# A change to a kernel

A Trainium2 kernel in Tile. Each change is traced through the code before it is run; then its result is given, and at the end why.

## The inputs

From the reference program:

~~~python
D_MODEL = 1024
BATCH = 1
SEQ = 512
DEPTH = 2
HEAD_DIM = 64
NSA_HEADS = 8
NSA_KV_GROUPS = 1
NSA_HPG = NSA_HEADS // NSA_KV_GROUPS
SB_HEADS = 4
SB_HEAD_DIM = 128
ROPE_THETA = 500000.0
ROT_DIM = HEAD_DIM // 4
CMP_BLOCK = 32
CMP_STRIDE = 16
CMP_HIDDEN = 256
SEL_BLOCK = 64
SEL_TOP_N = 8
WINDOW = 512
Q_BLOCK = 128
D_FF = 4 * D_MODEL
RMS_EPS = 1e-6
NSA_W = NSA_HEADS * HEAD_DIM
KV_W = NSA_KV_GROUPS * HEAD_DIM
SB_W = SB_HEADS * SB_HEAD_DIM
IN_W = NSA_W + 6 * KV_W + 3 * NSA_HEADS + 3 * SB_W + 2 * D_MODEL
GRID_W = 64
CTX_LEN = 256
N_MIXERS = 2
D_FF_2 = 4 * D_MODEL
N_MOD = 6
NORM_EPS = 1e-6
MLA_HEADS = 8
MLA_NOPE = 128
MLA_ROPE = 64
MLA_V = 128
MLA_Q_RANK = 384
MLA_KV_RANK = 256
ROPE_BASE = 10000.0
GLA_HEADS = 4
GLA_DK = D_MODEL // 2 // GLA_HEADS
GLA_DV = D_MODEL // GLA_HEADS
GLA_GATE_RANK = 16
GLA_TAU = 16.0
GLA_CHUNK = 64
_drawn_inputs = setup_inputs
def setup_inputs(seed=0):
    out = dict(first_inputs(seed))
    for name, value in second_inputs(seed + 1).items():
        if name != "x":
            out[name + "_2"] = value
    return out
def setup_inputs(seed=0):
    import zlib
    import numpy as np
    out = dict(_drawn_inputs(seed))
    spreads = {}
    factors = {'ctx_2': 2.671,
     'norm_g_2': 5.792,
     'mla_g_q_2': 8.0,
     'mla_g_kv_2': 8.0,
     'gla_b_gate_2': 6.349,
     'gla_g_o_2': 8.0}
    for name, (base, spread) in spreads.items():
        noise = np.random.default_rng([zlib.crc32(name.encode()), seed]).standard_normal(out[name].shape)
        drawn = base * np.exp(spread * noise) if base else spread * noise
        out[name] = jnp.asarray(drawn.astype(out[name].dtype))
    for name, factor in factors.items():
        out[name] = (out[name] * factor).astype(out[name].dtype)
    return out
~~~

## The kernel

This version passes the check below. Parts that the changes do not touch are left out, as marked.

~~~python
import math
from contextlib import ExitStack
from fractions import Fraction
import numpy as np
import concourse.bass as bass
import concourse.tile as tile
from concourse import mybir
from concourse.masks import make_identity
F32 = mybir.dt.float32
F32R = mybir.dt.float32r
I32 = mybir.dt.int32
AF = mybir.ActivationFunctionType
# ... lines 13 to 23 left out
SQK = 12
# ... lines 25 to 35 left out
        self.sl = [slice(a, a + 256) for a in range(0, n, 256)]
        self.all = slice(0, n)
        self.x = self.y = self.ht = self.r = self.acc = None
        self.chain = {}
class Builder:
# ... lines 41 to 51 left out
        self.wp = pool("wp", 2)
# ... lines 53 to 56 left out
        self.mm = pool("mm", 2, space=PSUM)
        self.sp = pool("sp", 4, space=PSUM)
        self.tp = pool("tp", 2, space=PSUM)
    def t(self, pool, shape, dt=F32, tag=None, bufs=None):
        self.n += 1
        kw = {}
        if tag is not None:
            kw["tag"] = tag
        if bufs is not None:
            kw["bufs"] = bufs
        return pool.tile(shape, dt, name=f"{tag or 'c'}_{self.n}", **kw)
    def ps(self, shape=(P, 512), dt=F32, pool=None, tag="mm"):
# ... lines 69 to 91 left out
        S.chain[sl.start] = gen
# ... lines 93 to 99 left out
    def ready(self, S, sl, ahead=True):
# ... lines 101 to 112 left out
    def act(self, out, in_, func, **kw):
# ... lines 114 to 118 left out
        elif func in (AF.Exp, AF.Ln) and self.table is not None:
# ... lines 120 to 128 left out
    def split(self, x, h, l):
        i = self.nc.scalar.copy(h, x).ins
        self.nc.vector.tensor_tensor(l, x, h.bitcast(F32), op=ALU.subtract)
        return i
    def wload(self, ap, both=False, pool=None, raws=(), after=()):
# ... lines 134 to 139 left out
        for a, b in ((0, hk), (hk, kt)):
            if a < b:
# ... lines 142 to 150 left out
                for x in range(a, b, step):
# ... lines 152 to 156 left out
                    e.tensor_tensor(l[:, x:z], raw[:, x - a:z - a], h[:, x:z].bitcast(F32), op=ALU.subtract)
        return h, l
    def wload_turned(self, ap, w):
# ... lines 160 to 163 left out
        h, lo = (o.rearrange("p k (b a e) -> p k b a e", a=2, b=2) for o in w)
        for b in range(2):
            nc.scalar.copy(h[:, :, b], x[:, :, :, b])
            nc.gpsimd.tensor_tensor(lo[:, :, b], x[:, :, :, b], h[:, :, b].bitcast(F32), op=ALU.subtract)
    def mac3(self, ps, wh, wl, mh, ml, first, last):
        nc = self.nc
        nc.tensor.matmul(ps, wh, mh, start=first, stop=False)
        nc.tensor.matmul(ps, wl, mh, start=False, stop=False)
        nc.tensor.matmul(ps, wh, ml, start=False, stop=last)
# ... lines 173 to 175 left out
    def feat_steps(self, out, ht, w, ms, sl, pool=None):
        ps = (self.ps(pool=self.sp, tag="s") if pool else self.ps())[:ms.stop - ms.start, :sl.stop - sl.start]
        out.append(ps)
        kt = len(ht)
        for k in range(kt):
            h, lo = ht[k]
            self.mac3(ps, w[0][:, k, ms], w[1][:, k, ms], h[:, sl], lo[:, sl], k == 0, k == kt - 1)
            yield
    def tok_steps(self, out, ht, w, n, i, pool=None):
        nc = self.nc
        ps = (self.ps(pool=self.sp, tag="s") if pool else self.ps())[:, :n]
        out.append(ps)
        sl = slice(i * P, (i + 1) * P)
        kt = len(ht)
        for k in range(kt):
            h, lo = ht[k]
            nc.tensor.matmul(ps, h[:, sl], w[0][:, k, :n], start=k == 0, stop=False)
            nc.tensor.matmul(ps, h[:, sl], w[1][:, k, :n], start=False, stop=False)
            nc.tensor.matmul(ps, lo[:, sl], w[0][:, k, :n], start=False, stop=k == kt - 1)
# ... lines 195 to 207 left out
        self.act(r, ps, AF.Ln, scale=1.0 / dim, bias=self.eps)
# ... lines 209 to 211 left out
    def inv_rms_cols(self, acc, dim, col, ps=None):
        nc = self.nc
        ps = (self.ps(pool=self.sp, tag="s") if ps is None else ps)[:, :2]
# ... lines 215 to 217 left out
        self.act(col, ps, AF.Ln, scale=1.0 / dim, bias=self.eps)
# ... lines 219 to 221 left out
    def total(self, acc, ps=None, first=True, last=True):
        if ps is None:
            ps = self.ps(pool=self.sp, tag="s")[:, :acc.shape[-1]]
        self.nc.tensor.matmul(ps, self.ones, acc, start=first, stop=last)
# ... lines 226 to 232 left out
    def add_sq(self, acc, x, first, s=None, eng=None):
        nc = self.nc
        if first:
            nc.scalar.activation(acc, x, AF.Square)
        else:
            if s is None:
                s = self.t(self.rp, [P, 256], F32, tag="sq", bufs=1)[:, :x.shape[-1]]
            nc.scalar.activation(s, x, AF.Square)
# ... lines 241 to 251 left out
        S.ht = [self.hpair(S.n) for _ in range(KT)]
    def scratch(self, S, k, sl):
        if S.y is not None:
            return S.y[:, k, sl]
        return self.t(self.tmp, [P, 512], F32, tag="t")[:, :256]
    def sum_sq(self, S, k, sl, ps):
        q = self.scratch(S, k, sl)
        self.nc.scalar.activation(q, S.x[:, k, sl], AF.Square)
        return self.total(q, ps, k == 0, k == KT - 1)
    def prep_plain(self, S, sl, gs, steps):
        nc = self.nc
        ps = None
        for k in steps:
            h, lo = (p[:, sl] for p in S.ht[k])
            x, g = S.x[:, k, sl], gs[:, k:k + 1]
            nc.scalar.activation(h, x, AF.Copy, scale=g)
            nc.vector.scalar_tensor_tensor(lo, x, g, h.bitcast(F32), op0=ALU.mult, op1=ALU.subtract)
# ... lines 269 to 271 left out
    def prep_mod(self, S, sl, gs, sh, steps):
        nc = self.nc
        ps = None
# ... lines 275 to 279 left out
        for k in range(KT):
            h, lo = (p[:, sl] for p in S.ht[k])
# ... lines 282 to 284 left out
            nc.vector.scalar_tensor_tensor(lo, t, sh[:, k:k + 1], h.bitcast(F32), op0=ALU.add, op1=ALU.subtract)
            yield
    def r_cols(self, r, sl, rc, first=0):
# ... lines 288 to 310 left out
        ps = self.ps(pool=self.tp, tag="tp")
# ... lines 312 to 317 left out
        ps = self.ps(pool=self.tp, tag="tp")
# ... lines 319 to 350 left out
        nc.gpsimd.memset(self.visb, 0.0)
        nc.gpsimd.affine_select(out=self.visb, in_=self.visb, pattern=[[P, 4], [-16, 32]], base=-31,
                                channel_multiplier=1, compare_op=ALU.is_ge, fill=-1e30)
        self.vis = self.t(c, [P, 4, 32], F32, tag="vis")
        nc.gpsimd.memset(self.vis, 1.0)
        nc.gpsimd.affine_select(out=self.vis, in_=self.vis, pattern=[[P, 4], [-16, 32]], base=-31,
                                channel_multiplier=1, compare_op=ALU.is_ge, fill=0.0)
        with self.tc.tile_pool(name="vec", bufs=1, reuse_waits="tile") as vp:
            self.rope_tables(vp)
            v2 = self.t(vp, [P, P], F32, tag="v2")
            nc.gpsimd.memset(v2, 0.0)
            row = 0
            self.vrow = {}
            for name, pat in (("ada_b_2", "l (k p) -> (l k) p"), ("mla_g_q_2", "l (k p) -> (l k) p"),
                              ("mla_g_kv_2", "l (k p) -> (l k) p"), ("gla_g_o_2", "l (k p) -> (l k) p"),
                              ("c_2", "l (k p) -> (l k) p"), ("c_ctx_2", "(k p) -> k p")):
                v = self.i[name].rearrange(pat, p=P)
                nc.sync.dma_start(v2[row:row + v.shape[0]], v)
                self.vrow[name] = row
                row += v.shape[0]
            self.g2 = self.t(c, [P, P], F32, tag="g2")
            ps = self.ps(pool=self.tp, tag="tp")
            nc.tensor.transpose(ps[:, :P], v2, self.ident)
            nc.scalar.copy(self.g2, ps[:, :P])
            self.sc = self.t(c, [P, 2, 8], F32, tag="sc")
            e = self.t(vp, [P, 16], F32, tag="silu")
            r0 = self.vrow["c_2"]
            cc = self.g2[:, r0:r0 + 16]
            nc.vector.tensor_scalar(e, cc, -1.0, 80.0, op0=ALU.mult, op1=ALU.min)
            self.act(e, e, AF.Exp)
            nc.vector.tensor_scalar(e, e, 1.0, None, op0=ALU.add)
            nc.vector.reciprocal(e, e)
            nc.vector.tensor_tensor(self.sc.rearrange("p a k -> p (a k)"), cc, e, op=ALU.mult)
    def vcol(self, name, k):
        c = self.vrow[name] + k
        return self.g2[:, c:c + 1]
    def rope_tables(self, vp):
        nc = self.nc
        ang = self.t(vp, [P, 4, 8], F32, tag="ang")
        for j, f in enumerate(ROPE_FREQ):
            nc.vector.tensor_scalar(ang[:, :, j], self.pos, f, None, op0=ALU.mult)
        x = self.t(vp, [P, 3, 4, 8], F32, tag="x3")
        n2 = self.t(vp, [P, 4, 8], F32, tag="n2")
        n1 = self.t(vp, [P, 4, 8], F32, tag="n1")
        tt = self.t(vp, [P, 4, 8], F32, tag="tt")
        big = 1.5 * 2.0 ** 23
        ts, stt = nc.vector.tensor_scalar, nc.vector.scalar_tensor_tensor
        ts(n2, ang, 2.0 ** -20, big, op0=ALU.mult, op1=ALU.add)
        ts(n2, n2, -big, None, op0=ALU.add)
        stt(tt, n2, -(2.0 ** 20), ang, op0=ALU.mult, op1=ALU.add)
        ts(n1, tt, 2.0 ** -10, big, op0=ALU.mult, op1=ALU.add)
        ts(n1, n1, -big, None, op0=ALU.add)
        stt(x[:, 0], n1, -(2.0 ** 10), tt, op0=ALU.mult, op1=ALU.add)
        (a20, b20), (a10, b10) = C20, C10
        ts(x[:, 1], n1, a10, None, op0=ALU.mult)
        ts(x[:, 2], n2, a20, None, op0=ALU.mult)
        xf = x.rearrange("p a b c -> p (a b c)")
        kk = self.t(vp, [P, 96], F32, tag="kk")
        def reduce(v, k):
            ts(k, v, 1.0 / (2 * math.pi), big, op0=ALU.mult, op1=ALU.add)
            ts(k, k, -big, None, op0=ALU.add)
            for piece in TWO_PI:
                stt(v, k, -piece, v, op0=ALU.mult, op1=ALU.add)
        reduce(xf, kk)
        s = self.t(vp, [P, 32], F32, tag="s32")
        nc.vector.tensor_tensor(s, xf[:, 0:32], xf[:, 32:64], op=ALU.add)
        nc.vector.tensor_tensor(s, s, xf[:, 64:96], op=ALU.add)
        stt(s, n1.rearrange("p a b -> p (a b)"), b10, s, op0=ALU.mult, op1=ALU.add)
        stt(s, n2.rearrange("p a b -> p (a b)"), b20, s, op0=ALU.mult, op1=ALU.add)
        reduce(s, kk[:, :32])
        c2 = self.t(vp, [P, 32], F32, tag="c32")
        ts(c2, s, math.pi / 2, -2 * math.pi, op0=ALU.is_gt, op1=ALU.mult)
        stt(c2, s, math.pi / 2, c2, op0=ALU.add, op1=ALU.add)
        lim = 3.1415925
        ts(s, s, lim, -lim, op0=ALU.min, op1=ALU.max)
        ts(c2, c2, lim, -lim, op0=ALU.min, op1=ALU.max)
        self.cos = self.t(self.const, [P, 4, 8], F32, tag="cos")
        self.sin = self.t(self.const, [P, 4, 8], F32, tag="sin")
        self.act(self.sin.rearrange("p a b -> p (a b)"), s, AF.Sin)
        self.act(self.cos.rearrange("p a b -> p (a b)"), c2, AF.Sin)
# ... lines 431 to 449 stand in the diff
            y = S.y[:, m, sl]
            if c == 0:
                nc.scalar.copy(y, ps)
            else:
                nc.vector.tensor_tensor(y, y, ps, op=ALU.add)
            if last:
                self.add_sq(S.acc[:, sl], y, m == 0, None, nc.gpsimd if sl.start and m < KT - 1 else nc.vector)
        w = []
        for u in range(2):
            w.append(self.wload(wv[:, 4 * c:4 * c + 4, u * 512:(u + 1) * 512]))
            if not last:
                for m in range(4):
                    for S, ht in zip(streams, parts):
                        put(S, 4 * u + m, S.all, self.feat_major(ht, w[u], slice(m * P, (m + 1) * P), S.all, m % 2))
                        self.tick()
        if last:
            for S, ht in zip(streams, parts):
                for sl in S.sl:
                    end = tail(S, sl) if tail and sl is S.sl[-1] else None
                    for m in range(KT):
                        ms = slice((m % 4) * P, (m % 4 + 1) * P)
                        put(S, m, sl, self.feat_major(ht, w[m // 4], ms, sl))
                        if m:
                            self.tick(LAST_TICKS[self.stage])
                        if end:
                            next(end)
                    if end:
                        self.settle()
                    self.chain(S, sl, end or finish(S, sl))
    def out_proj(self, w, streams, parts, finish):
        nc = self.nc
        self.stage += 1
        wv = w.rearrange("(k p) n -> p k n", p=P)
        part = dict(zip(streams, parts))
        def group(S, sl, w, m):
            ps = self.feat_major(part[S], w, slice((m % 2) * P, (m % 2 + 1) * P), sl)
            n = sl.stop - sl.start
            nc.scalar.copy(S.y[:, m, sl], ps)
            self.add_sq(S.acc[:, sl], ps, m == 0, self.t(self.tmp, [P, 512], F32, tag="t")[:, :n],
                        nc.gpsimd if m < 4 or sl.start and m < KT - 1 else nc.vector)
        unit = lambda u: self.wload(wv[:, :, u * 256:(u + 1) * 256])
        for u in range(2):
            w = unit(u)
            for m in range(2 * u, 2 * u + 2):
                for S in streams:
                    group(S, S.all, w, m)
        w = [unit(2), unit(3)]
        for S in streams:
            for sl in S.sl:
                for m in range(4, KT):
                    group(S, sl, w[m // 2 - 2], m)
                    if m > 4:
                        self.tick(OUT_TICKS[self.stage])
                self.chain(S, sl, finish(S, sl))
    def out_proj_rest(self, w, S, G, finish):
        nc = self.nc
        self.stage += 1
        wv = w.rearrange("(k p) n -> p k n", p=P)
        wb = self.wload(wv[:, :, 768:1024])
        wa = self.wload(wv[:, 6:8, 0:768])
        for i, sl in enumerate(S.sl):
            for n, m in enumerate((6, 7, 0, 1, 2, 3, 4, 5)):
                y = S.y[:, m, sl]
                if m < 6:
                    ps = self.feat_major(G.parts[6:8], wa, slice(m * P, (m + 1) * P), sl)
                    nc.vector.tensor_tensor(y, ps, G.y[m][i], op=ALU.add)
                else:
                    ps = self.feat_major(G.parts, wb, slice((m - 6) * P, (m - 5) * P), sl)
                    nc.scalar.copy(y, ps)
                self.add_sq(S.acc[:, sl], y, n == 0, self.t(self.tmp, [P, 512], F32, tag="t")[:, :256],
                            nc.gpsimd if n < 4 else nc.vector)
                if n or i:
                    self.tick(OUT_TICKS[self.stage])
            self.chain(S, sl, finish(S, sl))
    def mlp(self, w1, w2, streams, pool, finish, bg=None, tail=None):
        v1 = w1.rearrange("(k p) n -> p k n", p=P)
        v2 = w2.rearrange("(k p) n -> p k n", p=P)
        hid = {}
        def first(c):
            for S in streams:
                nb = 16 if len(streams) == 1 else 12
                hid[c, S] = [(self.t(pool, [P, S.n], F32R, tag=f"hid{S.n}", bufs=nb),
                              self.t(pool, [P, S.n], F32R, tag=f"hid{S.n}", bufs=nb)) for _ in range(4)]
            w = []
            for u in range(2):
                if bg is not None:
                    next(bg, None)
                    next(bg, None)
                w.append(self.wload(v1[:, :, c * 512 + u * 256:c * 512 + (u + 1) * 256], c == 0 and self.stage < 3))
                if c:
                    for m in range(2):
                        for S in streams:
                            part(w, c, S, S.all, 2 * u + m)
            if c == 0:
                for S in streams:
                    for sl in S.sl:
                        self.ready(S, sl)
                        for m in range(4):
                            part(w, c, S, sl, m)
                            self.tick(FIRST_TICKS[self.stage])
# ... lines 550 to 556 stand in the diff
                first(c + 1)
            if bg is not None:
                for _ in range(BG):
                    next(bg, None)
            self.second(v2, c, c == 7, [hid.pop((c, S)) for S in streams], streams, finish, tail)
        if bg is not None:
            for _ in bg:
                pass
    def gn(self, blk, l, i):
        c = blk * 64 + (l * 4 + i) * 8
        return self.g1[:, c:c + 8]
    def load_x(self, S, pool):
        nc = self.nc
        xt = []
        for i in range(4):
            if i == 2:
                self.norm_vectors()
                self.first = self.first_w(0, 512)
            a = self.t(pool, [P, D], F32, tag="xt", bufs=4)
            nc.sync.dma_start(a, self.i["x"][0, i * P:(i + 1) * P, :])
            xt.append(a)
        def steps(sl):
            i0 = sl.start // P
            for k in range(0, KT, 2):
                ps = self.ps(pool=self.tp, tag="tp")
                for kk in range(2):
                    for i in range(2):
                        c = (2 * kk + i) * P
                        nc.tensor.transpose(ps[:, c:c + P], xt[i0 + i][:, (k + kk) * P:(k + kk + 1) * P], self.ident)
                e = nc.scalar.copy if k % 4 else nc.vector.tensor_copy
                e(S.x[:, k:k + 2, sl], ps.rearrange("p (k n) -> p k n", k=2))
                yield k
                yield k + 1
        return steps
    def rope(self, src, dst, i, nh, pool):
        nc = self.nc
        x = src[:, :, 0:16].rearrange("p h (b e) -> p h b e", b=2)
        o = dst[:, :, 0:16].rearrange("p h (b e) -> p h b e", b=2)
        cos = self.cos[:, i, :][:, None, :].to_broadcast([P, nh, 8])
        sin = self.sin[:, i, :][:, None, :].to_broadcast([P, nh, 8])
        a = self.t(pool, [P, nh, 2, 8], F32, tag="ropea")
        b = self.t(pool, [P, nh, 2, 8], F32, tag="ropeb")
        for q in range(2):
            nc.vector.tensor_tensor(a[:, :, q], x[:, :, q], cos, op=ALU.mult)
            nc.vector.tensor_tensor(b[:, :, q], x[:, :, 1 - q], sin, op=ALU.mult)
        nc.vector.tensor_tensor(o[:, :, 0], a[:, :, 0], b[:, :, 0], op=ALU.subtract)
        nc.vector.tensor_tensor(o[:, :, 1], a[:, :, 1], b[:, :, 1], op=ALU.add)
    def first_w(self, l, c):
        w_in = self.i["w_in"][l].rearrange("(k p) n -> p k n", p=P)
        return self.wload(w_in[:, :, c:c + 256], True)
    def nsa_keys(self, l, S, w_in, N, pool, kp, between):
        nc = self.nc
        w0 = self.first or self.first_w(l, 512)
        wq = None if self.first else self.first_w(l, 0)
        self.first = None
        N.kth = self.t(pool, [P, 2, 512], F32R, tag="kth", bufs=1)
        N.ktl = self.t(pool, [P, 2, 512], F32R, tag="ktl", bufs=1)
        N.vsp = self.t(pool, [P, 4, 2, 2, 64], F32R, tag="vsp", bufs=1)
        k2 = self.t(kp, [P, 512], F32, tag="k2", bufs=1)
        v2 = self.t(kp, [P, 512], F32, tag="v2", bufs=1)
        N.gates = self.t(pool, [P, 4, 24], F32, tag="gates", bufs=1)
        N.qf = [self.t(pool, [P, 512], F32, tag="qf", bufs=4) for _ in range(4)]
        rc8 = self.t(pool, [P, 4], F32, tag="rc8", bufs=1)
        rc = S.rc
        kvs = []
        N.next, N.raw = 2, [self.cmp_raw(l, N, n) for n in range(2)]
        def query(w, u, i):
            ps = self.tok_major(S.ht, w, 256, i, u == 0)
            N.last = [nc.scalar.activation(N.qf[i][:, u * 256:(u + 1) * 256], ps, AF.Copy, scale=rc8[:, i:i + 1]).ins]
        def turn_cmp(i):
            sl = slice(i * P, (i + 1) * P)
            pt = self.ps(pool=self.tp, tag="tp")
            nc.tensor.transpose(pt[:, :P], kvs[i][:, 0:P], self.ident)
            o = 1 if i == 0 else 0
            for q, dst in ((0, k2), (64, v2)):
                nc.scalar.copy(dst[0:64, sl], pt[q:q + 64, :P])
                nc.vector.tensor_copy(dst[64:128, i * P - 1 + o:(i + 1) * P - 1], pt[q:q + 64, o:P])
        def keys(i):
            kvf = kvs[i]
            kv4 = kvf[:, 128:384].rearrange("p (t x d) -> p t x d", t=2, x=2)
# ... lines 637 to 641 left out
            self.split(vv, N.vsp[:, i, :, 0], N.vsp[:, i, :, 1])
# ... lines 643 to 648 left out
        def turn_keys(i, kd):
# ... lines 650 to 653 left out
            self.split(pt[:, :256].rearrange("p (t q) -> p t q", t=2), N.kth[:, :, sl], N.ktl[:, :, sl])
        nc.vector.memset(k2[64:128, 511:512], 0.0)
        nc.vector.memset(v2[64:128, 511:512], 0.0)
        for sl in S.sl:
# ... lines 658 to 713 left out
        at = self.turn_blocks(uk, kp)
        ps = self.ps()
# ... lines 716 to 719 left out
        self.split(ps[:, :32], N.kch, N.kcl)
        at = self.turn_blocks(uv, kp)
        at4 = self.t(kp, [P, 2, 4, 32], F32, tag="at4", bufs=1)
        nc.vector.tensor_copy(at4, at[:, :, None, :].to_broadcast([P, 2, 4, 32]))
        ps = self.ps()
# ... lines 725 to 727 left out
        self.split(ps[:, :64], vc[:, 0], vc[:, 1])
# ... lines 729 to 755 left out
    def compress(self, l, kv, src, pet, pool, N):
# ... lines 757 to 764 left out
        self.split(a, st[:, :, 0], st[:, :, 1])
        ps = self.ps(pool=self.sp, tag="s")
# ... lines 767 to 789 left out
        at = self.t(pool, [P, 2, 32], F32, tag="cat", bufs=2)
# ... lines 791 to 795 left out
        tiles = {}
# ... lines 797 to 826 left out
    def q_turned(self, qf, pool, tag):
# ... lines 828 to 830 left out
        self.split(qv, hl[:, :, 0], hl[:, :, 1])
# ... lines 832 to 853 left out
    def nsa_cmp(self, i, N, T, pool):
        nc = self.nc
        ps = self.ps(pool=self.sp, tag="s")
# ... lines 857 to 864 left out
        nc.vector.tensor_tensor(sc, sc, st[:, 0][:, :, None].to_broadcast([P, 8, 32]), op=ALU.subtract)
# ... lines 866 to 878 left out
        self.split(pt[:, :256].rearrange("p (g q) -> p g q", g=2), T.pch, T.pcl)
# ... lines 880 to 912 left out
    def nsa_out(self, i, pr, pp, N, T, outs, pool):
# ... lines 914 to 920 left out
        def turn(j):
# ... lines 922 to 928 left out
            self.split(pt.rearrange("p (t q) -> p t q", t=2), th, tl)
# ... lines 930 to 946 left out
        sl = slice(i * P, (i + 1) * P)
        self.split(o, outs[pr][0][:, sl], outs[pr][1][:, sl])
    def stick_breaking(self, l, S, w_in, extra, before_out, pool):
# ... lines 950 to 954 left out
        def project(u):
            for q, (base, sc) in enumerate(((920, P ** -0.5), (920 + 512, 1.0))):
                w = self.wload(w_in[:, :, base + u * 256:base + (u + 1) * 256])
                for x in range(2):
# ... lines 959 to 963 left out
                    lo = self.t(pool, [P, 512], F32R, tag="sqk", bufs=SQK)
                    self.split(f, h, lo)
                    parts[q, 2 * u + x] = (h, lo)
        def values():
            for u in range(2):
                w = self.wload(w_in[:, :, c0 + u * 256:c0 + (u + 1) * 256])
                for i in range(4):
# ... lines 971 to 975 left out
                    self.split(f, svh[i][:, sl], svl[i][:, sl])
# ... lines 977 to 990 left out
    def sb_weights(self, heads, pool):
        nc = self.nc
        zs, sph, spl, at = {}, {}, {}, {}
        for h, q, k in heads:
            for j in (3, 2, 1, 0):
# ... lines 996 to 1008 left out
                self.split(e, sph[h, j], spl[h, j])
                zs[h, j] = z
                self.fill(2)
        for h, _, _ in heads:
            for j in (3, 2, 1, 0):
# ... lines 1014 to 1025 left out
                self.split(a, ah, al)
# ... lines 1027 to 1029 left out
    def sb_out(self, at, heads, svh, svl, pool):
        outs = []
        for h in heads:
# ... lines 1033 to 1037 left out
            self.ahead = [self.split(po, *outs[-1])]
# ... lines 1039 to 1050 left out
    def hybrid(self, l, S, xd):
# ... lines 1052 to 1080 left out
        with tc.tile_pool(name=f"mid{l}", bufs=1, reuse_waits="tile") as mp:
# ... lines 1082 to 1085 left out
            with tc.tile_pool(name=f"sb{l}", bufs=2, reuse_waits="tile") as pool:
# ... lines 1087 to 1089 left out
                for u, w in enumerate(ws):
                    for m in range(4):
# ... lines 1092 to 1104 left out
                        h, lo = self.hpair()
                        nc.scalar.activation(h, a, AF.Copy, scale=0.5)
                        nc.vector.scalar_tensor_tensor(lo, a, 0.5, h.bitcast(F32), op0=ALU.mult, op1=ALU.subtract)
                        mt.append((h, lo))
                self.reload()
        return mt
    def block1(self):
# ... lines 1112 to 1126 left out
        for sl in L.sl:
            self.chain(L, sl, to_hybrid(0, sl, steps(sl)))
        for l in range(2):
            mt = self.hybrid(l, L, xd[l])
            if l == 1:
                C = Stream(CTX)
# ... lines 1133 to 1164 left out
    def ada(self, l, pool):
# ... lines 1166 to 1172 left out
        def total(u, acc):
            for s, a in enumerate(acc):
                h = self.t(self.tmp, [P, 512], F32R, tag="t")
                lo = self.t(self.tmp, [P, 512], F32R, tag="t")
                self.split(a, h, lo)
                ps = self.ps(pool=self.tp, tag="tp")
                nc.tensor.matmul(ps[0:1], self.onesr[:, 0:1], h, start=True, stop=False)
                nc.tensor.matmul(ps[0:1], self.onesr[:, 0:1], lo, start=False, stop=True)
# ... lines 1181 to 1270 left out
    def mla(self, L, C):
        nc, tc = self.nc, self.tc
        od = self.dram.tile([8, P, CTX + SEQ], F32, name="mla_o")
        M = type("M", (), {})()
# ... lines 1275 to 1277 left out
        with ExitStack() as last:
# ... lines 1279 to 1307 left out
            def split_low(S, sl, name, gname, parts, n):
                for k in range(n):
                    c = raw[name, S][:, k, sl]
                    g = self.vcol(gname, k)
                    h, lo = (p[:, sl] for p in parts[S][k])
                    nc.scalar.activation(h, c, AF.Copy, scale=g)
                    nc.vector.scalar_tensor_tensor(lo, c, g, h.bitcast(F32), op0=ALU.mult, op1=ALU.subtract)
                    yield
            def low_rank_r(S, sl, name, dim, r, col, f):
                a = acc[name, S][:, sl]
                o = sl.start // P + (0 if S is C else 2)
# ... lines 1319 to 1322 left out
                if r is not None:
# ... lines 1324 to 1329 left out
            def rotary_key(S, sl, w):
                ps = self.feat_major(S.ht, w, slice(0, 64), sl)
                kr = self.t(rpool, [P, 256], F32, tag="krt", bufs=1)
                if S is C:
# ... lines 1334 to 1339 left out
                self.split(kr, M.kr[S][0][:, sl], M.kr[S][1][:, sl])
# ... lines 1341 to 1369 left out
    def mla_heads(self, M, L, C, od, enter):
# ... lines 1371 to 1395 left out
        def key(x, S, k):
# ... lines 1397 to 1401 left out
            self.split(f, *k[x, S])
# ... lines 1403 to 1408 left out
        def project(hp, pool):
# ... lines 1410 to 1412 left out
            def query(x, S):
# ... lines 1414 to 1416 left out
                self.split(out[0], *q[x, S])
            def rope(S):
# ... lines 1419 to 1421 left out
                if S is L:
# ... lines 1423 to 1425 left out
                for r, o in zip((slice(0, 64), slice(64, 128)), qr[S]):
                    nc.scalar.copy(o[r], src[r])
                    t = slice(64 - r.start, 128 - r.start)
                    nc.vector.tensor_tensor(o[t], src[r], o[r].bitcast(F32), op=ALU.subtract)
            def value(i):
# ... lines 1431 to 1435 left out
                for k in range(2):
                    h, lo = M.kv[S][k]
                    nc.tensor.matmul(p3, h[:, sl], wv[0][:, k], start=k == 0, stop=False)
                    nc.tensor.matmul(p3, h[:, sl], wv[1][:, k], start=False, stop=False)
                    nc.tensor.matmul(p3, lo[:, sl], wv[0][:, k], start=False, stop=k == 1)
                f = self.t(self.tmp, [P, 512], F32, tag="t")[:, :256]
                nc.scalar.activation(f, ps, AF.Copy, scale=M.kc[:, i:i + 1])
                self.split(f, vh[:, i].rearrange("p h d -> p (h d)"), vl[:, i].rearrange("p h d -> p (h d)"))
# ... lines 1444 to 1505 left out
    def mla_soft(self, S, sl, q, k, qr, x, M, L, C, pool):
        nc = self.nc
        keys = ((C, 0), (L, 1)) if S is L else ((C, 0),)
# ... lines 1509 to 1511 left out
        for i in range(2):
            c = sl.start // P + i
            qs = slice(c * P, (c + 1) * P)
            col = M.qc[:, (0 if S is C else 2) + c:(0 if S is C else 2) + c + 1]
# ... lines 1516 to 1527 left out
            if S is L:
# ... lines 1529 to 1534 left out
            if S is L:
# ... lines 1536 to 1540 left out
    def mla_out(self, h, S, sl, pb, head, L, C, od, pool, parts):
# ... lines 1542 to 1544 left out
        nk = (CTX + (SEQ if S is L else 0)) // P
        po = self.ps()[:, :256]
        def turn(j):
# ... lines 1548 to 1553 left out
            self.split(pt, th, tl)
# ... lines 1555 to 1566 left out
        if parts is not None:
            self.split(po, *(p[:, sl] for p in parts))
# ... lines 1569 to 1571 left out
        off = sl.start + (CTX if S is L else 0)
        nc.sync.dma_start(od[h, :, off:off + 256], o)
    def mixed_parts(self, od, n, off, ks=range(KT)):
        out = []
        for k in ks:
            t = self.t(self.tmp, [P, 512], F32, tag="t")[:, :n]
            self.nc.sync.dma_start(t, od[k, :, off:off + n])
            h, lo = self.hpair(n)
            self.split(t, h, lo)
            out.append((h, lo))
# ... lines 1582 to 1587 left out
    def gla_first(self, L, C):
# ... lines 1589 to 1597 left out
        nc.gpsimd.tensor_tensor(w1[1][:, :, :, 0:16], raw, w1[0][:, :, :, 0:16].bitcast(F32), op=ALU.subtract)
# ... lines 1599 to 1603 left out
    def gla(self, L, C, pool, late):
# ... lines 1605 to 1611 left out
        def low_rank(S, sl):
            z = G.z[S][:, sl]
            ps = self.feat_major(S.ht, w1, slice(0, 64), sl)
            for a in range(2):
                r, r2 = slice(32 * a, 32 * a + 16), slice(64 + 32 * a, 64 + 32 * a + 16)
                nc.scalar.copy(z[r], ps[r])
                nc.vector.tensor_tensor(z[r2], ps[r], z[r].bitcast(F32), op=ALU.subtract)
        def head(hd, dense):
# ... lines 1620 to 1623 left out
            def key(S, sl):
                out = []
                yield from self.feat_steps(out, S.ht, wkq, slice(0, P), sl)
                off = 0 if S is C else CTX
# ... lines 1628 to 1632 left out
            def value(i):
# ... lines 1634 to 1636 left out
                self.split(out[0], *J.v[i])
            if dense:
                wkq, wv = first_qk, first_v
                for S, sl in runs:
# ... lines 1641 to 1643 left out
                    if S is L:
                        yield from query(sl)
                    o = sl.start // P + (0 if S is C else 2)
# ... lines 1647 to 1700 left out
        nc.gpsimd.tensor_tensor(G.w2[1], w2r, G.w2[0].bitcast(F32), op=ALU.subtract)
# ... lines 1702 to 1717 left out
    def gla_head(self, hd, J, G, L, C, yd, pool):
# ... lines 1719 to 1723 left out
        def state(a, k, i, S):
# ... lines 1725 to 1728 left out
            if S is None:
# ... lines 1730 to 1734 left out
        def scaled(a, i, S):
            h = self.t(pool, [P, 256], F32R, tag="gsh", bufs=2)
            lo = self.t(pool, [P, 256], F32R, tag="gsl", bufs=2)
            col = ec[i][:, a, 0:1]
            nc.scalar.activation(h, S, AF.Copy, scale=col)
            nc.vector.scalar_tensor_tensor(lo, S, col, h.bitcast(F32), op0=ALU.mult, op1=ALU.subtract)
            return h, lo
        def gates(i, hd=hd):
# ... lines 1743 to 1754 left out
            nc.vector.scalar_tensor_tensor(e, pg, 0.0, e, op0=ALU.min, op1=ALU.subtract)
            gh = self.t(pool, [P, 2, P], F32R, tag="ggh", bufs=2)
            gl = self.t(pool, [P, 2, P], F32R, tag="ggl", bufs=2)
            self.split(e.rearrange("p (a n) -> p a n", a=2), gh, gl)
# ... lines 1759 to 1782 left out
        def turn(i):
# ... lines 1784 to 1787 left out
            if i >= 2:
                xs[i] = pair("gx", 2, (P, 2, P))
                self.split(x, *xs[i])
                qf[i], qb[i] = pair("gqf", 4), pair("gqb", 3)
                self.split(y[:, 0], *qf[i])
                self.split(y[:, 1], *qb[i])
            if i != 2:
                kb[i] = pair("gkb", 2)
                self.split(pt[:, P:2 * P], *kb[i])
            if i != 5:
                kf[i] = pair("gkf", 4)
                self.split(pt[:, 0:P], *kf[i])
        def inside(i):
# ... lines 1801 to 1814 left out
            self.split(m, *a)
# ... lines 1816 to 1823 left out
        S = Sf = None
# ... lines 1825 to 1846 left out
        S = Sf
        ys = {}
        def close(i):
# ... lines 1850 to 1856 left out
            nc.scalar.activation(y, o, AF.Square, accum_out=w)
# ... lines 1858 to 1862 left out
        def put(i):
            c = i - 2
            pt = self.ps(pool=self.tp, tag="tp")
            for x in range(2):
# ... lines 1867 to 1869 left out
                if hd == 3 and c % 2:
                    sl = slice((c - 1) * P, (c + 1) * P)
                    self.split(yt[x][:, sl], *(p[:, sl] for p in G.parts[6 + x]))
# ... lines 1873 to 1890 left out
    def block2(self, L, C, xld):
# ... lines 1892 to 1894 left out
        for l in range(2):
            streams = [L, C] if l == 0 else [L]
            self.leaving = ExitStack()
            xp = self.leaving.enter_context(tc.tile_pool(name=f"ffmx{l}", bufs=1, side="right", reuse_waits="tile"))
            with tc.tile_pool(name=f"ffmh{l}", bufs=1, reuse_waits="tile") as pool:
                for S, xd in zip(streams, (xld if l == 0 else xl1, self.xcd)):
# ... lines 1901 to 1904 left out
                def mid_step(S, sl):
                    m = self.mod[l, 0 if S is L else 1]
                    S.ht = parts[0 if S is L else 1]
                    return self.prep_mod(S, sl, m[:, 4], m[:, 3], self.residual(S, sl, m[:, 2]))
                def end_step(S, sl, l=l):
                    s = 0 if S is L else 1
                    steps = self.residual(S, sl, self.mod[l, s][:, 5])
                    if l == 0:
                        m = self.mod[1, s]
                        yield from self.prep_mod(S, sl, m[:, 1], m[:, 0], steps)
                        if S is L:
# ... lines 1916 to 1918 left out
                if l == 0:
                    self.out_proj(self.i["mla_w_o_2"][0], streams, parts, mid_step)
# ... lines 1921 to 1923 left out
                self.mlp(self.i["mlp_w1_2"][l], self.i["mlp_w2_2"][l], streams, pool, end_step, tail=tail)
# ... lines 1925 to 2046 left out
~~~

## The check

Each version is built for the chip and then run in the instruction-level simulator with its race detector on. The run must end, and the outputs must be finite and agree with the reference within bounds. A version can fail by a data race, a semaphore race, a deadlock, NaN or inf, wrong values, a read of memory that it has not written, or a refusal by the build. The simulator fills memory that was never written with NaN and refuses most reads of bytes that still belong to an earlier tile. Tile gives a tile its slot at its first write; tiles of one tag take their slots in the order in which the code first writes them, while other ready work may be reordered; a deadlock over slots is found when the kernel is built. The race detector takes semaphore waits and drains, with what follows from them, as order. Queue order serves between TensorE's matmuls and transposes, except in the row-tile case below; on another engine it does not order a compute instruction's write after an earlier compute instruction's read, whatever the distance. It also counts as data races, when nothing orders them, two engines on one PSUM bank and 32-partition quadrant, reads included; two matmuls from different row tiles of one tiling mode into one bank and quadrant; and two Pool instructions in which different Q7 cores both read or both write the same 16 partitions, the cores being counted from each operand's start partition. A wait on an engine's compute instruction covers its earlier compute instructions. Most reads of SBUF or PSUM bytes last written under another tensor's name are refused, padding included.

## Change 1, to the kernel above

~~~diff
--- before.py
+++ after.py
@@ -431,19 +431,16 @@
         self.reload()
         self.dump("cos", self.cos)
         self.dump("sin", self.sin)
-    def square_parts(self, ps, r, h, lo, quick):
+    def square_parts(self, ps, r, h, lo):
         nc = self.nc
         a = self.t(self.tmp, [P, 512], F32, tag="t")[:, :ps.shape[-1]]
         if r is not None:
             nc.vector.scalar_tensor_tensor(a, ps, 0.0, r, op0=ALU.max, op1=ALU.mult)
+            nc.scalar.activation(ps, a, AF.Square)
         else:
             nc.scalar.activation(a, ps, AF.Relu)
-        nc.scalar.activation(h, a, AF.Square)
-        if quick:
-            nc.scalar.activation(a, a, AF.Square)
-        else:
-            nc.vector.tensor_tensor(a, a, a, op=ALU.mult)
-        nc.vector.tensor_tensor(lo, a, h.bitcast(F32), op=ALU.subtract)
+            nc.vector.scalar_tensor_tensor(ps, ps, 0.0, a, op0=ALU.max, op1=ALU.mult)
+        self.split(ps, h, lo)
     def second(self, wv, c, last, parts, streams, finish, tail):
         nc = self.nc
         def put(S, m, sl, ps):
@@ -550,7 +547,7 @@
         def part(w, c, S, sl, m):
             ps = self.feat_major(S.ht, w[m // 2], slice((m % 2) * P, (m % 2 + 1) * P), sl, c == 0 and m % 2)
             h, lo = hid[c, S][m]
-            self.square_parts(ps, None if S.r is None else S.r[:, sl], h[:, sl], lo[:, sl], c == 0)
+            self.square_parts(ps, None if S.r is None else S.r[:, sl], h[:, sl], lo[:, sl])
         first(0)
         for c in range(8):
             if c < 7:
~~~

### Trace

1. The diff, hunk by hunk.
- Hunk 1, `square_parts`: the parameter `quick` goes. The square of the hidden activation is now written back into the PSUM tile `ps`. In the `r is not None` branch ScalarE writes it; in the other branch VectorE writes it in place. `self.split(ps, h, lo)` then forms both halves from `ps`. Touched: `a` (pool `tmp`, tag "t", [128, n] fp32), `ps` (pool `mm` or `sp`), `h`, `lo` (F32R tiles of tag `hid{S.n}`), `S.r`.
- Hunk 2, `part` inside `mlp`: the call drops the argument `c == 0`. No shape or index changes.

2. The signature. Hunk 2 passes four arguments, `ps`, the `r` slice, `h[:, sl]`, `lo[:, sl]`, which match the new definition. The only printed caller is `part`. Whether another caller sits in the omitted lines cannot be seen.

3. Where `ps` comes from. `part` calls `self.feat_major(S.ht, w[m // 2], ..., sl, c == 0 and m % 2)`. The body of `feat_major` is left out. The printed `feat_steps` takes a fresh tile, `(self.ps(pool=self.sp, tag="s") if pool else self.ps())[:ms.stop - ms.start, :sl.stop - sl.start]`, of default shape `(P, 512)` and dtype F32, which is one 2 KiB bank.
- c = 0: `sl` is 256 wide, so `ps` is [128, 256]. m = 0 and 2 use `mm`, m = 1 and 3 use `sp`.
- c = 1 to 7: `sl` is `S.all`, so `ps` is [128, 512] for L and [128, 256] for C, always from `mm` with 2 slots.

4. Branch `r is not None`, instruction by instruction.
- VectorE: `scalar_tensor_tensor(a, ps, 0.0, r, op0=ALU.max, op1=ALU.mult)` is unchanged and gives a = max(ps, 0)·r.
- ScalarE, new: `activation(ps, a, AF.Square)` reads SBUF `a` and writes PSUM `ps`.
Is a ScalarE write to PSUM legal? The Trainium skill, "PSUM — Partial Sum Buffer", allows ScalarE and VectorE to write PSUM in 4-byte dtypes, and lets VectorE take at most one tensor input from PSUM. `ps` is F32 and starts at column 0 of its bank, so the write qualifies.
Can the write overtake the VectorE read of `ps`? The Square reads `a`, which that same VectorE instruction writes. The wait on `a` is therefore a wait on the read of `ps` having finished. That one dependency closes both the write-after-read and the two-engines-on-one-bank question.

5. Branch `r is None`.
- ScalarE: `activation(a, ps, AF.Relu)`, unchanged.
- VectorE, new: `scalar_tensor_tensor(ps, ps, 0.0, a, op0=ALU.max, op1=ALU.mult)`.
Operands: one tensor input from PSUM (`ps`), one from SBUF (`a`), and an immediate scalar. The one-PSUM-input limit is met, since the output is not an input count. Only one input is in SBUF, so the start-partition rule for two SBUF inputs has nothing to compare.
In place: source and destination are the identical access pattern, element for element. With a PSUM operand the two-port modes, which split the pattern in halves, cannot engage.
Order: the instruction reads `a`, so it waits for the Relu, which is the earlier reader of the bank.
Value: max(ps, 0)·relu(ps) = relu(ps)², as the old `a·a` gave.

6. `self.split(ps, h, lo)`: `self.nc.scalar.copy(h, x)` then `tensor_tensor(l, x, h.bitcast(F32), op=ALU.subtract)`.
- The copy reads `ps` after the new write. In branch 4 writer and reader are both ScalarE; in branch 5 the writer is VectorE. In both, the read-after-write is on one tile that Tile tracks, and Tile emits the wait from the access history; no manual semaphore is involved.
- Do ScalarE and VectorE read the same bank at once? The subtract reads `h`, which the copy writes, so it starts after the copy has completed. The two reads of the bank are serial.
- The subtract has one PSUM input and one SBUF input, both from partition 0. The output `lo` is in SBUF.
- Who writes the bytes read? The matmuls wrote [128, n] under the name of `ps`; the new write covers the same [128, n]; the split reads the same [128, n]. For n = 256 columns 256 to 511 are never touched.

7. Values. Old: h = round(ScalarE Square(a)), lo = a² − h. New: p = a² in fp32 in PSUM, h = p rounded to F32R, lo = p − h. The sum h + lo equals p up to the rounding of `lo`. In branch 4, p comes from the ScalarE Square; the Trainium skill, "ScalarE: Activation LUTs", lists square under a 1 ULP budget and warns that budgets are stop criteria; at fp32 this is about 1e-7 relative. No new exp, log or division appears, and squares of finite activations stay finite.

8. Written-bits. Does the engine write disturb later accumulation? VectorE and ScalarE writes leave the bits alone. After the write no matmul adds to this tile: its group ended with `stop=last` at k = kt − 1. The next tile in the slot begins with `nc.tensor.matmul(ps, wh, mh, start=first, stop=False)` at k = 0, where `first` is true, so it clears the bits of the bank and overwrites the square left behind. Stale squares never enter a sum.

9. Slot lifetime of `ps`. It now lives until the subtract, three instructions longer. Run `first(1)` with one stream: u = 0, m = 0 takes `mm` slot A, m = 1 takes slot B, u = 1, m = 0 needs A again and waits for the subtract of the first part. What does that subtract need? A "t" slot for `a` (needed before the change too, while `ps` was held), and now slots for `h` and `lo` while `ps` is still held.

10. The `hid` slots. One stream: `nb = 16`, 8 tiles per c. Order is `first(0)`, `first(1)`, `second(0)`, `first(2)`, `second(1)`, through `first(7)`, `second(6)`, `second(7)`. hid[0] and hid[1] fill 16 slots. hid[2] needs those of hid[0], freed by `second(0)`, which is earlier in program order. The same holds for c = 4 and c = 7.
Two streams: `nb = 12` against 16 tiles. hid[1] would need four slots of hid[0] before `second(0)` is issued. This count disagrees with a passing kernel, so it is resolved here. In `block2`, `streams = [L, C]` at l = 0, tags `hid512` and `hid256`, 12 slots each, and each needs 8 + 8.

11. Resolving step 10. `first(1)` writes m = 0, 1 (4 tiles, total 12), then m = 2, 3 must wait for `second(0)` to release hid[0]. In `second(0)`, `for u in range(2)` reads all four pairs of hid[0] in every one of 8 output groups, so hid[0] is released only after its last group. Those groups use `feat_major(..., S.all, m % 2)`: even m takes `mm`, odd m takes `sp`.
Before the change, the m = 2 part released its bank after the first instruction wrote `a`; only the writes of `h` and `lo` waited, holding "t" slots. Tile could schedule `second(0)` ahead of them.

12. After the change, with two streams, c = 1, u = 1: part (L, m = 2) takes an `mm` slot and cannot release it until `h` and `lo` of hid[1, L][2] have slots. Part (C, m = 2) takes the other `mm` slot and waits likewise on `hid256`. Both slots of `mm = pool("mm", 2)` are held. `second(0)` group m = 0 needs an `mm` tile, and tiles of one tag are first written in code order, so it comes after all four u = 1 parts. Part (L, 3) already finds no slot. The cycle: hid slots wait on `second(0)`, `second(0)` waits on `mm`, `mm` waits on hid slots. In the old code the four parts passed through `mm`, parking four `a` tiles; the depth of `tmp` is left out.

13. Weighing. Operands, ordering and values in steps 4 to 8 close. The slot cycle of step 12 is certain on every schedule, arises in `block2` at l = 0, and is found at build, before any simulated access. The version is expected to fail by deadlock over the `mm` and `hid` slots.

Verdict before the run: it deadlocks (chance of passing: 6 in 100).

### Result

The version deadlocked.

~~~text
DeadlockException: Deadlock detected!
Tile wh_3933_21947 (needed by I-21951, InstTensorCopy from kernel.py::153) is waiting for a slot of tag 'wh' of pool 'wp' (bufs=2); all of that tag's slots are held by wh_3909_21695, wh_3921_21825.
Tile wraw_3964_22091 (needed by I-22092, InstDMACopy from kernel.py::148) is waiting for a slot of tag 'wraw' of pool 'wp' (bufs=3); all of that tag's slots are held by wraw_3935_21949, wraw_3936_21953, wraw_3963_22087.
Tile hid512_3885_21553 (needed by I-21733, InstTensorCopy from kernel.py::130) is waiting for a slot of tag 'hid512' of pool 'ffmh0' (bufs=12); all of that tag's slots are held by hid512_3825_21038, hid512_3826_21039, hid512_3827_21040, hid512_3828_21041, hid512_3829_21042, hid512_3830_21043, hid512_3831_21044, hid512_3832_21045, hid512_3881_21549, hid512_3882_21550, hid512_3883_21551, hid512_3884_21552.
Tile mm_3917_21765 (needed by I-21766, InstMatmult from kernel.py::170) is waiting for a slot of tag 'mm' of pool 'mm' (bufs=2); all of that tag's slots are held by mm_3913_21705, mm_3915_21735.
Tile hid256_3893_21561 (needed by I-21763, InstTensorCopy from kernel.py::130) is waiting for a slot of tag 'hid256' of pool 'ffmh0' (bufs=12); all of that tag's slots are held by hid256_3833_21046, hid256_3834_21047, hid256_3835_21048, hid256_3836_21049, hid256_3837_21050, hid256_3838_21051, hid256_3839_21052, hid256_3840_21053, hid256_3889_21557, hid256_3890_21558, hid256_3891_21559, hid256_3892_21560.
If the tiles on a line above must be live at the same time, raise bufs= for their tag or give some of them another tag.
  line 2040, in kernel: with tile.TileContext(nc) as tc, ExitStack() as ctx:
~~~

## Trying a fix

Step 12 found it. mm_3913 and mm_3915 are held while their splits wait for hid512_3885 and hid256_3893; mm_3917 is the third part. Slots of hid512_3825 to 3832 and hid256_3833 to 3840 need `second(0)`, so with two streams it must precede `first(1)`.

~~~diff
--- before.py
+++ after.py
@@ -551,5 +551,5 @@
         first(0)
         for c in range(8):
-            if c < 7:
+            if c < 7 and len(streams) == 1:
                 first(c + 1)
             if bg is not None:
@@ -557,4 +557,6 @@
                     next(bg, None)
             self.second(v2, c, c == 7, [hid.pop((c, S)) for S in streams], streams, finish, tail)
+            if c < 7 and len(streams) > 1:
+                first(c + 1)
         if bg is not None:
             for _ in bg:
~~~

With two streams each `first(c + 1)` now follows `second(c)`, so a part holding `mm` waits only on readers already placed ahead of it. Eight live tiles per tag fit in 12, and `wp` still serves its loads in order. One stream keeps its order and 16 slots. The main risk is left-out code: pending chain steps or wload choices might depend on the old order. Data flow and sums do not change. Chance of passing: 86 in 100.

The patched version passed the check.

The run confirms that the build finds a slot order and that the check passes; it was not run on a chip. The patch cures the fault and keeps the whole change. It gives up tracing `first(c + 1)` ahead of `second(c)` with two streams. "it must precede `first(1)`" is too strong: with these slot counts it would have been enough for the u = 1 parts to follow `second(0)`. Its two hunks were tested only together.

## Why change 1 failed

The rule comes from the code and the message: a tile keeps its slot until its last use, and a cycle over slots stops the build. The kernel before the change overcommitted `hid` the same way, but there the only reader of `ps` was the instruction that writes `a`. The bank was therefore freed before the wait for `h` and `lo` began.

On a chip. The build stops while the instructions are being ordered, so no program exists and nothing reaches a chip.

The trace in hindsight. Step 12 decided it, on the count of steps 10 and 11. Step 3 and the `mm`/`sp` split in step 11 rested on the left-out `feat_major`; the message, with two `mm` tiles held and a third waiting, agrees for the `mm` parts at c = 1 and shows nothing of `sp`. Step 12 left the depth of `tmp` open, and the cycle does not need it. The patched version passes with the PSUM write-back in every `mlp` call, so steps 6 to 8 are borne out in the simulator. Which branch of `r` each call takes is not printed, so the run bears out step 4 or step 5 only where its branch is taken, and the chip is not settled.

To carry over. When a change makes a tile keep its slot until a tile of another tag has been written, as `ps` here waits for `h` and `lo`, count that other tag's live tiles against `bufs` for every stream count. The build deadlocks if three things hold together: the live tiles exceed `bufs`, the missing slots are freed only by later work that needs the first tag, and the waiting tiles hold all of the first tag's slots.
